# A change to a kernel

A Trainium2 kernel in raw Bass. Each change is traced through the code before it is run; then its result is given, and at the end why.

## The inputs

From the reference program:

~~~python
D_MODEL = 1024
BATCH = 1
SEQ = 256
DEPTH = 1
MIX_WIDTH = D_MODEL
HEAD_DIM = 64
ATTN_WIDTH = MIX_WIDTH // 2
N_Q_HEADS = ATTN_WIDTH // HEAD_DIM
N_KV_HEADS = 2
KV_GROUP = N_Q_HEADS // N_KV_HEADS
KV_WIDTH = N_KV_HEADS * HEAD_DIM
WINDOW = 128
ATTN_BLOCK = 128
LRU_WIDTH = MIX_WIDTH - ATTN_WIDTH
LRU_BLOCKS = 8
LRU_BLOCK_W = LRU_WIDTH // LRU_BLOCKS
CONV_WIDTH = 4
LRU_C = 8.0
IN_SPLITS = [ATTN_WIDTH, ATTN_WIDTH + KV_WIDTH, ATTN_WIDTH + 2 * KV_WIDTH, ATTN_WIDTH + 2 * KV_WIDTH + LRU_WIDTH]
IN_COLS = ATTN_WIDTH + 2 * KV_WIDTH + 2 * LRU_WIDTH
N_EXPERTS = 32
TOP_K = 4
D_EXPERT = D_MODEL
SWIGLU_LIMIT = 7.0
SWIGLU_ALPHA = 1.702
MOE_BLOCK = 256
EPS = 1e-6
DEPTH_2 = 2
GRID_W = 64
ROPE_THETA = 10000.0
Q_BLOCK = 128
MLA_HEADS = 8
MLA_Q_LORA = 256
MLA_KV_LORA = 128
MLA_NOPE = 64
MLA_ROPE = 32
MLA_V = 64
MLA_QK = MLA_NOPE + MLA_ROPE
GQA_HEADS = 8
GQA_KV_HEADS = 2
GQA_HEAD_DIM = 64
POOL_WINDOWS = (2, 4, 8, 16)
POOL_GROUPS = 4
POOL_GROUP = 128
CONV_W = 3
def setup_inputs(seed=0):
    out = dict(first_inputs(seed))
    for name, value in second_inputs(seed + 1).items():
        if name != "x":
            out[name + "_2"] = value
    return out
def setup_inputs(seed=0):
    import zlib
    import numpy as np
    out = dict(_drawn_inputs(seed))
    spreads = {}
    factors = {'b_rg_a': 8.0,
     'b_rg_x': 8.0,
     'sinks': 8.0,
     'b_router': 3.63,
     'b_gu': 6.686,
     'b_down': 8.0,
     'mla_q_norm_g_2': 6.686,
     'mla_q_head_g_2': 7.095,
     'mla_k_head_g_2': 6.75,
     'gqa_q_head_g_2': 8.0,
     'gqa_k_head_g_2': 8.0,
     'ffn_conv_b_2': 5.591}
    for name, (base, spread) in spreads.items():
        noise = np.random.default_rng([zlib.crc32(name.encode()), seed]).standard_normal(out[name].shape)
        drawn = base * np.exp(spread * noise) if base else spread * noise
        out[name] = __import__('jax').numpy.asarray(drawn.astype(out[name].dtype))
    for name, factor in factors.items():
        out[name] = (out[name] * factor).astype(out[name].dtype)
    return out
~~~

## The kernel

This version passes the check below. Parts that the changes do not touch are left out, as marked.

~~~python
from contextlib import ExitStack
import numpy as np
import concourse.bass as bass
from concourse import mybir
F32 = mybir.dt.float32
I32 = mybir.dt.int32
U32 = mybir.dt.uint32
ALU = mybir.AluOpType
ACT = mybir.ActivationFunctionType
AX = mybir.AxisListType
P = 128
T = 256
TT = T // P
D = 1024
DT = D // P
EPS = 1e-6
HD = 64
NH = 8
NE = 32
TOPK = 4
NL = 2
MQ = 96
FF = 2816
FT = FF // P
POOLS = (2, 4, 8, 16)
PAD = 8
NEG = -1.0e30
FEW = 64
LIMIT, ALPHA = 7.0, 1.702
RING = 24576
LRING = 16384
HEAP = 21600
STOP = None
LCH = {"act": 1, "dve": 117, "pool": 17, "expert": 8}
class Signal:
    def __init__(self, sem, per=0):
        self.sem, self.per = sem, per
    def at(self, count, run=None):
        return count if run is None else run * self.per + count
class Chain:
    def __init__(self, eng, raised, run=None):
        self.eng, self.raised, self.run, self.n = eng, raised, run, 0
    def mark(self, ins):
        self.n += 1
        ins.then_inc(self.raised.sem, 1)
    def settle(self):
        self.eng.wait_ge(self.raised.sem, self.raised.at(self.n, self.run))
    def step(self, ins):
        self.mark(ins)
        self.settle()
class Fills:
    def __init__(self, order, nbanks, first=0):
        self.order, self.nbanks, self.first = order, nbanks, first
        self.index = {name: n for n, (name, _) in enumerate(order)}
        self.count = {"act": 0, "dve": 0}
        self.drain = []
        for _, who in order:
            self.count[who] += 1
            self.drain.append((who, self.count[who]))
    def bank(self, name):
        return self.first + self.index[name] % self.nbanks
    def full(self, name):
        return self.index[name] + 1
    def before(self, name):
        n = self.index[name] - self.nbanks
        return self.drain[n] if n >= 0 else None
class Stream:
    def __init__(self, pieces, words, again=False):
        self.names = [n for n, _ in pieces]
        self.at, self.over = {}, {}
# ... lines 71 to 85 left out
    def here(self, name):
        return [self.names[i] for i in self.over[name] if i >= 0]
class Arrivals:
    def __init__(self, signals, dmas):
        self.where, count = {}, [0] * len(signals)
        for n, (name, k) in enumerate(dmas):
            i = n % len(signals)
            count[i] += 16 * k
            self.where[name] = (signals[i], count[i])
        for sig, c in zip(signals, count):
            sig.per = c
    def sem(self, name):
        return self.where[name][0].sem
    def here(self, name, run=None):
        sig, count = self.where[name]
        return sig.sem, sig.at(count, run)
def constants():
# ... lines 103 to 111 left out
    parts["slots"] = np.tile(np.arange(T, dtype=float), (P, 1))
    parts["experts"] = np.tile(np.arange(NE, dtype=float), (P, 1))
    def rope(rot):
        rows = T // 64
        row = np.repeat(np.arange(rows, dtype=np.float32), 64)
        col = np.tile(np.arange(64, dtype=np.float32), rows)
        n = rot // 4
        inv = (np.float32(10000.0) ** (-np.arange(n, dtype=np.float32) / np.float32(n))).astype(np.float32)
        ang = np.concatenate([row[:, None] * inv, col[:, None] * inv], 1).astype(np.float32)
        return np.cos(ang).T, np.sin(ang).T
    def swap(n, base, half):
        m = np.zeros((P, P))
        for r in range(n):
            q = (r - base) % (2 * half) if r >= base else None
            partner = r if q is None else (r + half if q < half else r - half)
            m[partner, r] = 1.0
        return m
    c, s = rope(HD)
    parts["swap_g"] = swap(P, 0, HD // 2)
    parts["cos_g"] = np.concatenate([c, c, c, c], 0)
    parts["sin_g"] = np.concatenate([-s, s, -s, s], 0)
    c, s = rope(32)
    z = np.zeros((32, T))
    parts["swap_m"] = swap(MQ, 64, 16)
    parts["cos_m"] = np.concatenate([z + 1, z + 1, c, c, z], 0)
    parts["sin_m"] = np.concatenate([z, z, -s, s, z], 0)
    t = np.arange(T)
    inv = [1.0 / (np.clip(t + w - w // 2, 0, T) - np.clip(t - w // 2, 0, T)) for w in POOLS]
    parts["mean"] = np.tile(np.concatenate(inv), (P, 1))
    at, off = {}, 0
    for k, v in parts.items():
        at[k] = (off, v.shape[1])
        off += v.shape[1]
    return np.concatenate(list(parts.values()), 1).astype(np.float32), at
VEC1 = {"b_ada": 48, "c": 8, "g_mix": 8, "conv_w": 16, "conv_b": 4, "b_rg_a": 4, "b_rg_x": 4, "lam": 4,
        "g_attn": 4, "g_lru": 4, "g_ffn": 8, "g_final": 8, "sinks": 8, "b_router": 32, "b_gu": NE * 16}
VEC2 = {"attn_norm": 8, "q_norm": 2, "kv_norm": 1, "q_head": 1, "k_head": 1, "gq_head": 1, "gk_head": 1,
        "pool_scale": 4, "ffn_norm": 8, "conv_w": 3 * 2 * FT, "conv_b": 2 * FT}
def columns(table):
    at, off = {}, 0
    for k, n in table.items():
        at[k] = (off, n)
        off += n
    return at, off
def build(nc, dram, out, stop=None):
    ctx = ExitStack()
    CAT = dram["const_at"]
    V1, V1N = columns(VEC1)
    V2, V2N = columns(VEC2)
    CN = dram["consts"].shape[1]
    def sb(name, shape, dt=F32):
        return ctx.enter_context(nc.sbuf_tensor(name, shape, dt))
    def signal(name, per=0):
        return Signal(ctx.enter_context(nc.semaphore(name)), per)
    with ctx:
        ring = sb("ring", [P, RING])
        heap = sb("heap", [P, HEAP])
        xT = sb("xT", [P, DT, T])
        consts = sb("consts_sb", [P, CN])
        vec1 = sb("vec1", [P, V1N])
        vec2_all = sb("vec2_all", [P, NL, V2N])
        vec2 = sb("vec2", [P, V2N])
        counts_i = sb("counts_i", [1, NE + 1], I32)
        psum = [ctx.enter_context(nc.psum_tensor(f"bank{b}", [P, 512], F32))[:, :] for b in range(8)]
        def const(name, n=None):
            o, w = CAT[name]
            return consts[:, o:o + (n or w)]
        def v1(name, i=None):
            o, w = V1[name]
            return vec1[:, o:o + w] if i is None else vec1[:, o + i:o + i + 1]
        def v2(name, i=None):
            o, w = V2[name]
            return vec2[:, o:o + w] if i is None else vec2[:, o + i:o + i + 1]
        class Carve:
            def __init__(self, spare=False):
                self.areas = [[heap, 0, HEAP]] + ([[ring, LRING, RING]] if spare else [])
            def __call__(self, *shape):
                n = int(np.prod(shape))
                for a in self.areas:
                    if a[1] + n <= a[2]:
                        ap = a[0][:, a[1]:a[1] + n]
                        a[1] += n
                        break
                else:
                    raise ValueError(f"no room for {shape}")
                if len(shape) == 2:
                    return ap.rearrange("p (a b) -> p a b", a=shape[0])
                if len(shape) == 3:
                    return ap.rearrange("p (a b c) -> p a b c", a=shape[0], b=shape[1])
                return ap
        mixer = [(f"ada{j}", 8 * 512) for j in range(4)] + [("w_q", 8 * 512), ("w_kv", 8 * 384), ("w_xr", 8 * 512),
                 ("w_xg", 8 * 512)] + [(f"ada{j}", 8 * 512) for j in range(4, 12)] \
            + [("w_o0", 8 * 512), ("w_o1", 8 * 512), ("w_route", 8 * NE)]
        mix_stream = Stream(mixer, RING)
        MIX_LAST = {**{f"ada{j}": f"ad{j // 4}" for j in range(12)}, "w_q": "q1", "w_kv": "v", "w_xr": "xr1", "w_xg": "xg1",
                    "w_o0": "mo1", "w_o1": "mo3", "w_route": "rt"}
        EXPERT = [(f"gu{j}", 8 * 2 * 256) for j in range(4)] + [(f"dn{j}", 2 * D) for j in range(4)]
        exp_stream = Stream(EXPERT, RING)
        layer = [("w_lat", 8 * 416), ("w_gq", 8 * 512), ("w_gkv", 8 * 384), ("w_pool", 8 * 512), ("w_uq", 2 * 768),
                 ("w_ukv", 1024), ("pool_w", 4 * P)] + [(f"gate{j}", 8 * 3 * 256) for j in range(4)] \
            + [(f"br{b}", 4 * D) for b in range(3)] + [(f"wo{j}", 8 * 512) for j in range(2)] \
            + [(f"up{j}", 8 * 2 * 256) for j in range(FT // 2)] + [(f"down{j}", FT * 256) for j in range(4)]
        lay_stream = Stream(layer, LRING, again=True)
        LAY_LAST = {"w_lat": "ckv", "w_gq": "gq1", "w_gkv": "gv", "w_pool": "po1", "w_uq": "uq3", "w_ukv": "uv1",
                    "pool_w": "pl1", **{f"gate{j}": f"ga{3 * j + 2}" for j in range(4)},
                    **{f"br{b}": f"br3{b}" for b in range(3)}, **{f"wo{j}": f"wo{2 * j + 1}" for j in range(2)},
                    **{f"up{j}": f"up{2 * j + 1}" for j in range(FT // 2)}, **{f"down{j}": f"dn{j}" for j in range(4)}}
        def piece(stream, name, a, b=None):
            o = stream.at[name]
            ap = ring[:, o:o + stream.size[name]]
            return ap.rearrange("p (k n) -> p k n", k=a) if b is None else \
                ap.rearrange("p (k g n) -> p k g n", k=a, g=b)
# ... lines 224 to 257 left out
        lru_d = xr[:, :, 3:3 + T]
        b_down = heap[0:NE, 19800:19800 + D]
        assert take.areas[0][1] <= 19800, take.areas
        MIXFILLS = Fills([("ss1", "dve"), ("ad0", "act"), ("at0", "dve"), ("q0", "act"), ("q1", "act"), ("kd", "act"), ("v", "act"),
# ... lines 262 to 267 left out
                         + [(f"mo{i}", "dve") for i in range(4)]
                         + [("ss2", "dve"), ("rt", "dve"), ("rank", "dve"), ("ht0", "act"), ("ht1", "act"),
                            ("ht2", "act"), ("ht3", "act"), ("gT", "act")], 8)
        mix_full = signal("mix_full")
# ... lines 272 to 274 left out
        zeroed = signal("zeroed")
        sq_ready, var_ready, std_ready = signal("sq_ready"), signal("var_ready"), signal("std_ready")
        h_ready = signal("h_ready")
        negmax_ready, exp_ready = signal("negmax_ready"), signal("exp_ready")
# ... lines 279 to 301 left out
        expert_end = take_e.areas[0][1]
        router_at = HEAP - TT * 320
        assert expert_end <= router_at, (expert_end, router_at)
        router = heap[:, router_at:HEAP].rearrange("p (a b) -> p a b", a=TT)
        lg, top8, place, gexp, gsum = (router[:, :, 0:32], router[:, :, 32:40], router[:, :, 40:48],
                                       router[:, :, 48:52], router[:, :, 52:54])
# ... lines 308 to 326 left out
        xin_ready = signal("xin_ready")
        take = Carve(spare=True)
        L = {}
        L["h"] = take(DT, T)
# ... lines 331 to 366 left out
        LF = Fills(order, 8)
# ... lines 368 to 373 left out
        S = {name: signal(f"l_{name}", per) for name, per in {
# ... lines 375 to 380 left out
        def gu_out(w, s, f):
            if w == FEW:
                return psum[2 + s % 2][:, 0:4 * w].rearrange("p (g f w) -> p g f w", g=2, f=2)[:, :, f, :]
            if w == T:
                return psum[2 * (s % 2) + f].rearrange("p (g w) -> p g w", g=2)
            return psum[s][:, 2 * w * f:2 * w * (f + 1)].rearrange("p (g w) -> p g w", g=2)
        def tiles_of(bank, w, x, first, parts):
            for a in range(2):
                last = nc.tensor.matmul(bank[0:parts, T * a:T * (a + 1)], w, x[0:parts, first + a, :],
                                        start=True, stop=True)
            return last
        block = ctx.enter_context(nc.Block())
        @block.sync
        def _(sp):
            sp.dma_start(xT[:, :, :], dram["xT"].rearrange("(k p) t -> p k t", p=P)).then_inc(small_in.sem, 16)
            sp.dma_start(vec1[:, :], dram["vec1"]).then_inc(small_in.sem, 16)
            sp.dma_start(consts[:, :], dram["consts"]).then_inc(small_in.sem, 16)
# ... lines 398 to 430 left out
            if stop == "mix":
                sp.wait_ge(x1_ready.sem, 1)
                sp.dma_start(out.rearrange("(k p) t -> p k t", p=P), xT[:, :, :]).then_inc(out_stored.sem, 16)
                sp.wait_ge(out_stored.sem, 16)
                return
# ... lines 436 to 448 left out
            def after_mixer(name):
                lo = exp_stream.at[name]
                return mix_full.sem, max(MIXFILLS.full(MIX_LAST[m]) for m, w in mixer
                                         if mix_stream.at[m] < lo + exp_stream.size[name] and mix_stream.at[m] + w > lo)
            def after_expert(e):
                def free(name):
                    j = int(name[2])
                    if name.startswith("gu"):
                        return gu_full.sem, gu_full.at(j + 1, e)
                    return (dn_used.sem, dn_used.at(j + 1, e)) if j < 3 else (y_full.sem, y_full.at(2, e))
                return free
# ... lines 460 to 462 left out
            if stop == "moe":
                sp.wait_ge(xin_ready.sem, 8)
                sp.dma_start(out.rearrange("(k p) t -> p k t", p=P), xT[:, :, :]).then_inc(out_stored.sem, 16)
                sp.wait_ge(out_stored.sem, 16)
                return
# ... lines 468 to 536 left out
            sp.wait_ge(S["x4"].sem, NL * S["x4"].per)
            sp.dma_start(out.rearrange("(k p) t -> p k t", p=P), xT[:, :, :]).then_inc(out_stored.sem, 16)
            sp.wait_ge(out_stored.sem, 16)
        @block.tensor
        def _(pe):
            mm = nc.tensor.matmul
            def product(outp, w, x, nk):
                for k in range(nk):
                    last = mm(outp, w(k), x(k), start=k == 0, stop=k == nk - 1)
                return last
            def opened(fills, drained, name, run=None):
                b = fills.before(name)
                if b:
                    pe.wait_ge(drained[b[0]].sem, drained[b[0]].at(b[1], run))
                return psum[fills.bank(name)]
            def halves(bank, parts=P):
                return bank[0:parts, :].rearrange("p (a b) -> p a b", a=2)
            ident = const("ident")
            pe.wait_ge(small_in.sem, 7 * 16)
            def mix(name):
                return opened(MIXFILLS, mix_drained, name)
            pe.wait_ge(sq_ready.sem, 1)
            b = mix("ss1")
            product(b[:, 0:T], lambda k: const("ones"), lambda k: sq[:, k, :], DT).then_inc(mix_full.sem, 1)
# ... lines 561 to 591 left out
            for h in range(NH):
                b = mix(f"s{h}")
                r = slice(HD * (h % 2), HD * (h % 2) + HD)
                mm(b[:, 0:P], qT[r, h // 2, 0:P], kT[r, h // 4, 0:P], start=True, stop=True)
                mm(b[:, P:3 * P], qT[r, h // 2, P:T], kT[r, h // 4, :], start=True, stop=True) \
                    .then_inc(mix_full.sem, 1)
            pe.wait_ge(conv_ready.sem, 1)
            w = w_rg
            for g in range(2):
                for i in range(2):
                    b = halves(mix(f"rg{2 * g + i}"))
                    for a in range(2):
                        t = 2 * i + a
                        for r in (slice(0, HD), slice(HD, P)):
                            last = mm(b[r, a, :], w[r, 4 * g + t, :], xc[r, t, :], start=True, stop=True)
                    last.then_inc(mix_full.sem, 1)
            modulation(1)
            pe.wait_ge(probs_ready.sem, 1)
            for h in range(NH):
# ... lines 611 to 614 left out
                if h % 2:
                    b = mix(f"o{h // 2}")
                    for g in (h - 1, h):
# ... lines 618 to 620 left out
                        pt = pT[:, g % 2, :]
                        mm(b[r, 0:P], vtok[:, 0, kv], pt[:, 0:P], start=True, stop=True)
                        mm(b[r, P:T], vtok[:, 0, kv], pt[:, P:2 * P], start=True, stop=False)
                        last = mm(b[r, P:T], vtok[:, 1, kv], pt[:, 2 * P:3 * P], start=False, stop=True)
                    last.then_inc(mix_full.sem, 1)
            modulation(2)
# ... lines 627 to 639 left out
            if stop == "mix":
                return
            pe.wait_ge(sq_ready.sem, 2)
            b = mix("ss2")
            product(b[:, 0:T], lambda k: const("ones"), lambda k: sq[:, k, :], DT).then_inc(mix_full.sem, 1)
            pe.wait_ge(h_ready.sem, 16)
            pe.wait_ge(*mix_in.here("w_route"))
            w = piece(mix_stream, "w_route", 8)
            b = mix("rt")
            for t in range(TT):
                last = product(b[:, NE * t:NE * (t + 1)], lambda k: h2T[:, k, P * t:P * (t + 1)],
# ... lines 651 to 653 left out
            b = mix("rank")
            mm(b[:, 0:NE], const("earlier"), chosen[:, 0, :], start=True, stop=True)
            mm(b[:, NE:2 * NE], const("ones"), chosen[:, 0, :], start=True, stop=False)
            mm(b[:, NE:2 * NE], const("earlier"), chosen[:, 1, :], start=False, stop=True)
            mm(b[0:1, 64:96], const("ones", 1), chosen[:, 0, :], start=True, stop=False)
            mm(b[0:1, 64:96], const("ones", 1), chosen[:, 1, :], start=False, stop=True).then_inc(mix_full.sem, 1)
            for i in range(4):
                b = mix(f"ht{i}")
# ... lines 662 to 669 left out
            last.then_inc(mix_full.sem, 1)
            acc = [psum[4 + d // 2][:, T * (d % 2):T * (d % 2) + T] for d in range(DT)]
            pe.wait_ge(mix_drained["act"].sem, MIXFILLS.count["act"])
            pe.wait_ge(mix_drained["dve"].sem, MIXFILLS.count["dve"])
            for d in range(DT):
                mm(acc[d], b_down[:, P * d:P * (d + 1)], gateT[0:NE, :], start=d % 2 == 0, stop=False,
                   skip_group_check=True)
            pe.wait_ge(slots_ready.sem, 2)
            def gather(tile, c):
                for d in range(DT):
                    last = product(psum[2 + d // 4][:, P * (d % 4):P * (d % 4 + 1)],
                                   lambda t: htok[:, t, P * d:P * (d + 1)], lambda t: c[:, t, P * tile:P * (tile + 1)], TT)
                return last
            def gather_next(e):
                pe.wait_ge(pick_ready.sem, pick_ready.at(2, e))
                gather(0, pick).then_inc(xg_full.sem, 1)
            def expert(e, w):
# ... lines 687 to 691 left out
                for t in range(TT):
                    for j in range(js):
                        last = nc.tensor.transpose(psum[0][:, T * j + P * t:T * j + P * (t + 1)],
                                                   pickg[:, t, FEW + P * j:FEW + P * (j + 1)], ident)
                last.then_inc(sg_full.sem, 1)
                pe.wait_ge(sg_drained.sem, sg_drained.at(1, e))
                def xg_w(k):
                    return xgT[:, :, k, :] if js == 2 else xgT[:, 0, k, :]
# ... lines 700 to 711 left out
                for j in range(js):
                    pe.wait_ge(gu_drained.sem, gu_drained.at(2 if w < T else 3 + j, e))
                    for k in range(DT):
# ... lines 715 to 718 left out
                        for half in range(2):
                            last = mm(psum[2 * j + half], hid_w[:, k, P * j:P * (j + 1)],
                                      wt[:, k % 2, 512 * half:512 * (half + 1)], start=k == 0, stop=k == DT - 1)
                            if k == DT - 1 and js == 1:
# ... lines 723 to 730 left out
                for j in range(js):
                    for d in range(DT):
                        if js == 1 and d % 4 == 0:
                            pe.wait_ge(y_drained.sem, y_drained.at(1 + d // 4, e))
                        if js == 2 and d == 0:
                            pe.wait_ge(y_drained.sem, y_drained.at(1 + j, e))
                        last = mm(acc[d], y_sb[:, j, P * d:P * (d + 1)], sgT[:, j, :], start=False, stop=True,
                                  skip_group_check=True)
                last.then_inc(combined.sem, 1)
            def expert_few(e):
                both = (slice(0, FEW), slice(FEW, P))
                def gate_up(s):
                    pe.wait_ge(exp_in[f"gu{s}"].sem, 2 * exp_in[f"gu{s}"].at(16, e))
                    wt = piece(exp_stream, f"gu{s}", 8, 2)
                    for k in range(DT):
                        for f in range(2):
                            last = mm(psum[s % 2][both[f], 0:2 * P], xgT[:, 0, k, 0:FEW], wt[:, k, :, P * f:P * (f + 1)],
                                      start=k == 0, stop=k == DT - 1)
                    last.then_inc(gu_full.sem, 1)
                def turn(s):
                    pe.wait_ge(gu_taken.sem, gu_taken.at(s + 1, e))
                    if s >= 2:
                        pe.wait_ge(gu_drained.sem, gu_drained.at(s - 1, e))
                    for g in range(2):
                        last = nc.tensor.transpose(psum[2 + s % 2][:, P * g:P * (g + 1)], pre_tok[:, s % 2, g, :], ident)
                    last.then_inc(turned_full.sem, 1)
                pe.wait_ge(xg_drained.sem, xg_drained.at(1, e))
                gate_up(0)
                for s in range(1, 4):
                    gate_up(s)
                    turn(s - 1)
                for f in range(2):
                    for t in range(TT):
                        last = nc.tensor.transpose(psum[0][:, T * f + P * t:T * f + P * (t + 1)],
                                                   pickg[:, t, FEW * (1 - f):FEW * (1 - f) + P], ident)
                last.then_inc(sg_full.sem, 1)
                turn(3)
                for k in range(DT):
                    if k % 2 == 0:
                        pe.wait_ge(exp_in[f"dn{k // 2}"].sem, exp_in[f"dn{k // 2}"].at(16, e))
                        pe.wait_ge(hid_ready.sem, hid_ready.at(k // 2 + 1, e))
                    wt = piece(exp_stream, f"dn{k // 2}", 2)[:, k % 2, :].rearrange("p (c f n) -> p c f n", f=2, n=P)
                    for f in range(2):
                        last = mm(psum[1][both[f], :], hid[:, FEW * k:FEW * (k + 1)], wt[:, :, f, :],
                                  start=k == 0, stop=k == DT - 1)
                        if k == DT - 1:
                            last.then_inc(y_full.sem, 1)
                    if k % 2 and k < DT - 1:
                        last.then_inc(dn_used.sem, 1)
                gather_next(e)
                pe.wait_ge(sg_drained.sem, sg_drained.at(1, e))
                for c in range(DT // 2):
                    if c % 2 == 0:
                        pe.wait_ge(y_drained.sem, y_drained.at(1 + c // 2, e))
                    last = mm(psum[4 + c], y_sb[:, 0, P * c:P * (c + 1)], sgT.rearrange("p a b -> p (a b)"), start=False,
                              stop=True, skip_group_check=True)
                last.then_inc(combined.sem, 1)
            pe.wait_ge(pick_ready.sem, 1)
            gather(0, pick).then_inc(xg_full.sem, 1)
            with pe.Fori(0, NE) as e:
                n = pe.value_load(counts_i[0:1, bass.ds(e, 1)], min_val=0, max_val=T)
                with pe.If(n > P):
                    expert(e, T)
                with pe.Else():
                    with pe.If(n > FEW):
                        expert(e, P)
                    with pe.Else():
                        expert_few(e)
            pe.wait_ge(xg_drained.sem, xg_drained.at(1, NE))
            pe.wait_ge(sq_ready.sem, 3)
            product(psum[0][:, 0:T], lambda k: const("ones"), lambda k: hT[:, k, :], DT).then_inc(fin_full.sem, 1)
            if stop == "moe":
                return
            with pe.Fori(0, NL) as l:
                def lay(name):
                    return opened(LF, lay_drained, name, l)
                def arrived(name):
                    pe.wait_ge(*lay_in.here(name, l))
                def tiles(name, w, cols, x, nk=DT, parts=P):
                    b = halves(lay(name), parts)
                    for a in range(2):
                        c = cols + parts * a
                        last = product(b[:, a, :], lambda k: w[:, k, c:c + parts], x, nk)
                    last.then_inc(lay_full.sem, 1)
                def squares(name, ones, x, groups, parts=P):
                    b = halves(lay(name), parts)
                    for a, (o, nk) in enumerate(groups):
                        last = product(b[:, a, :], lambda k: ones, lambda k: x[0:parts, o + k, :], nk)
                    last.then_inc(lay_full.sem, 1)
                def done(sig, n=1):
                    pe.wait_ge(S[sig].sem, S[sig].at(n, l))
                def drained_act(name):
                    pe.wait_ge(lay_drained["act"].sem, lay_drained["act"].at(LF.drain[LF.index[name]][1], l))
                h = lambda k: L["h"][:, k, :]
                def gates(n):
                    if n % 3 == 0:
                        arrived(f"gate{n // 3}")
                    w = piece(lay_stream, f"gate{n // 3}", 8, 3)
                    b = halves(lay(f"ga{n}"))
                    for a in range(2):
                        last = product(b[:, a, :], lambda k: w[:, k, n % 3, P * a:P * (a + 1)], h, DT)
                    last.then_inc(lay_full.sem, 1)
                done("sq1")
                b = lay("ss1")
                product(b[:, 0:T], lambda k: const("ones"), lambda k: L["sq"][:, k, :], DT).then_inc(lay_full.sem, 1)
                done("h1")
                arrived("w_lat")
                w = piece(lay_stream, "w_lat", 8)
                tiles("cq", w, 0, h)
                b = halves(lay("ckv"))
# ... lines 841 to 874 left out
                for i in range(4):
                    b = halves(lay(f"uk{i}"))
                    for a in range(2):
                        last = mm(b[0:HD, a, :], w[:, 2 * i + a, 0:HD], L["ckv"], start=True, stop=True)
                    last.then_inc(lay_full.sem, 1)
                for t in range(TT):
                    b = lay(f"uv{t}")
                    mm(b[:, :].rearrange("p (a b) -> p a b", a=NH), L["ckv"][:, P * t:P * (t + 1)], w[:, :, HD:P],
                       start=True, stop=True).then_inc(lay_full.sem, 1)
                done("gn")
                for i in range(2):
# ... lines 886 to 890 left out
                for i in range(2):
                    b = halves(lay(f"pl{i}"))
                    for a in range(2):
                        last = mm(b[:, a, :], w[:, 2 * i + a, :], L["pool"][:, 2 * i + a, PAD:PAD + T],
                                  start=True, stop=True)
                    last.then_inc(lay_full.sem, 1)
                gates(2)
# ... lines 898 to 914 left out
                for i in range(2 * NH + 2):
                    if i < 2 * NH:
# ... lines 917 to 928 left out
                        for a in range(2):
                            last = mm(b[:, a, :], q[:, P * a:P * (a + 1)], k, start=True, stop=True)
                        last.then_inc(lay_full.sem, 1)
                    if 1 <= i <= 2 * NH:
# ... lines 933 to 942 left out
                    if i >= 3 and i % 2:
                        b = lay(f"o_{att[i - 3]}")
                        for g in (i - 3, i - 2):
# ... lines 946 to 948 left out
                            for st in range(2):
                                v = L["mv"][:, st, HD * n:HD * (n + 1)] if att[g][0] == "m" else \
                                    L["gv"][:, st, HD * (n // 4):HD * (n // 4 + 1)]
                                last = mm(b[r, 0:T], v, L["pT"][:, g % 4, T * st:T * (st + 1)],
                                          start=st == 0, stop=st == 1)
                        last.then_inc(lay_full.sem, 1)
# ... lines 955 to 984 left out
        def _(act):
# ... lines 986 to 988 left out
            def full(name):
                act.wait_ge(mix_full.sem, MIXFILLS.full(name))
                return psum[MIXFILLS.bank(name)]
            def out_of(name, dst, src=None, func=ACT.Copy, **kw):
                b = full(name)
                f(dst, b[:, :].rearrange("p (a b) -> p a b", a=2) if src is None else src(b), func, **kw) \
                    .then_inc(mix_drained["act"].sem, 1)
            f(sq[:, :, :], xT[:, :, :], ACT.Square).then_inc(sq_ready.sem, 1)
            act.wait_ge(var_ready.sem, 1)
            f(rstd[:, 0, :], rstd[:, 0, :], ACT.Sqrt).then_inc(std_ready.sem, 1)
# ... lines 999 to 1032 left out
            for h in range(NH):
                b = full(f"pt{h}")
                f(pT[:, h % 2, :], b[:, 0:384], ACT.Copy).then_inc(mix_drained["act"].sem, 1)
                if h % 2:
                    out_of(f"o{h // 2}", attnT[:, h // 2, :], lambda b: b[:, 0:T])
# ... lines 1038 to 1050 left out
            act.wait_ge(x1_ready.sem, 1)
            f(sq[:, :, :], xT[:, :, :], ACT.Square).then_inc(sq_ready.sem, 1)
            act.wait_ge(var_ready.sem, 2)
            f(rstd[:, 0, :], rstd[:, 0, :], ACT.Sqrt).then_inc(std_ready.sem, 1)
# ... lines 1055 to 1060 left out
            b = full("gT")
            f(gateT[0:NE, :], b[0:NE, 0:T], ACT.Copy).then_inc(mix_drained["act"].sem, 1)
            act.wait_ge(slots_ready.sem, 2)
            def gathered(e):
                act.wait_ge(xg_full.sem, xg_full.at(1, e))
                for i in range(2):
                    ins = f(xgT[:, 0, 4 * i:4 * i + 4, :], psum[2 + i].rearrange("p (a b) -> p a b", a=4), ACT.Copy)
                ins.then_inc(xg_drained.sem, 1)
            def expert(e, w):
# ... lines 1070 to 1076 left out
                for j in range(js):
                    if js == 2:
                        act.wait_ge(y_full.sem, y_full.at(j + 1, e))
                    for half in range(2):
                        if js == 1:
                            act.wait_ge(y_full.sem, y_full.at(half + 1, e))
                        ins = f(y_sb[:, j, 512 * half:512 * (half + 1)], psum[2 * j + half], ACT.Copy)
                        if js == 1:
                            ins.then_inc(y_drained.sem, 1)
                    if js == 2:
                        ins.then_inc(y_drained.sem, 1)
            def expert_few(e):
                def gates(s):
                    act.wait_ge(pre_ready.sem, pre_ready.at(s + 1, e))
                    o = 512 * (s % 2)
                    f(act_s[:, o:o + 2 * FEW], act_g[:, o:o + 2 * FEW], ACT.Sigmoid, scale=ALPHA).then_inc(sig_ready.sem, 1)
                for s in range(4):
                    act.wait_ge(gu_full.sem, gu_full.at(s + 1, e))
                    if s >= 2:
                        act.wait_ge(turned_full.sem, turned_full.at(s - 1, e))
                    f(pre_tok[:, s % 2, :, :], psum[s % 2][:, 0:2 * P].rearrange("p (a b) -> p a b", a=2), ACT.Copy) \
                        .then_inc(gu_taken.sem, 1)
                    if s:
                        gates(s - 1)
                gates(3)
                act.wait_ge(y_full.sem, y_full.at(2, e))
                for half in range(2):
                    f(y_sb[:, 0, T * half:T * (half + 1)], psum[1][:, T * half:T * (half + 1)], ACT.Copy) \
                        .then_inc(y_drained.sem, 1)
            gathered(0)
            with act.Fori(0, NE) as e:
                n = act.value_load(counts_i[0:1, bass.ds(e, 1)], min_val=0, max_val=T)
                with act.If(n > P):
                    expert(e, T)
                with act.Else():
                    with act.If(n > FEW):
                        expert(e, P)
                    with act.Else():
                        expert_few(e)
                gathered(e + 1)
            act.wait_ge(x2_ready.sem, 8)
            f(hT, xT[:, :, :], ACT.Square).then_inc(sq_ready.sem, 1)
            act.wait_ge(var_ready.sem, 3)
            f(rstd[:, 0, :], rstd[:, 0, :], ACT.Sqrt).then_inc(std_ready.sem, 1)
            if stop == "moe":
                return
            act.wait_ge(xin_ready.sem, 8)
            with act.Fori(0, NL) as l:
                a = Chain(act, l_achain, l)
                def full(name):
                    act.wait_ge(lay_full.sem, lay_full.at(LF.full(name), l))
                    return psum[LF.bank(name)]
                def own(name):
                    act.wait_ge(lay_drained["act"].sem, lay_drained["act"].at(LF.drain[LF.index[name]][1], l))
                def out_of(name, dst, src=None, func=ACT.Copy, **kw):
                    b = full(name)
                    f(dst, b[:, :].rearrange("p (a b) -> p a b", a=2) if src is None else src(b), func, **kw) \
                        .then_inc(lay_drained["act"].sem, 1)
                def ready(sig, n=1):
                    act.wait_ge(S[sig].sem, S[sig].at(n, l))
                def two(b):
                    return b.rearrange("p (a b) -> p a b", a=2)
                def gates(n):
                    o = 8 * (n % 3) + 2 * (n // 3)
                    out_of(f"ga{n}", L["gates"][:, o:o + 2, :], func=ACT.Tanh, scale=0.5)
                ready("vecs")
                f(L["sq"], xT[:, :, :], ACT.Square).then_inc(S["sq1"].sem, 1)
                ready("var1")
                f(L["rs"][:, 0, :], L["rs"][:, 0, :], ACT.Sqrt).then_inc(S["std1"].sem, 1)
                out_of("cq", L["cq"])
                b = full("ckv")
                f(L["ckv"], b[:, 0:T], ACT.Copy)
                f(L["krope"][64:96, :], b[64:96, T:2 * T], ACT.Copy).then_inc(lay_drained["act"].sem, 1)
                out_of("gq0", L["gq"][:, 0:2, :])
                out_of("gq1", L["gq"][:, 2:4, :])
                out_of("gk", L["gk"])
                out_of("gv", L["gv"], lambda b: two(b)[:, :, 0:P])
                out_of("po0", L["pool"][:, 0:2, PAD:PAD + T])
                out_of("po1", L["pool"][:, 2:4, PAD:PAD + T])
                ready("lvar")
                f(L["rs"][:, 0:2, :], L["rs"][:, 0:2, :], ACT.Sqrt).then_inc(S["lstd"].sem, 1)
# ... lines 1158 to 1165 left out
                own("ckv")
                f(L["mk"][64:96, :, :], L["krope"][64:96, :].unsqueeze(1).to_broadcast([32, NH, T]), ACT.Copy) \
                    .then_inc(S["krope"].sem, 1)
                own("uq3")
# ... lines 1170 to 1204 left out
                ready("x3")
                f(L["sq"], xT[:, :, :], ACT.Square).then_inc(S["sq2"].sem, 1)
                ready("var2")
                f(L["rs"][:, 0, :], L["rs"][:, 0, :], ACT.Sqrt).then_inc(S["std2"].sem, 1)
# ... lines 1209 to 1222 left out
        def _(dve):
# ... lines 1224 to 1226 left out
            def full(name):
                dve.wait_ge(mix_full.sem, MIXFILLS.full(name))
                return psum[MIXFILLS.bank(name)]
            def taken(ins):
                ins.then_inc(mix_drained["dve"].sem, 1)
            def own(name):
                dve.wait_ge(mix_drained["dve"].sem, MIXFILLS.drain[MIXFILLS.index[name]][1])
            def variance(name, dst, n, ready):
                taken(v.tensor_scalar(dst, full(name)[:, 0:T], 1.0 / n, EPS, ALU.mult, ALU.add))
                own(name)
                v.reciprocal(dst, dst).then_inc(ready.sem, 1)
# ... lines 1238 to 1254 left out
            def modulation(r):
                b = full(f"at{r}").rearrange("p (b g n) -> p g b n", b=4, g=4)[:, :, :, 0]
                taken(v.tensor_tensor(modT[:, 16 * r:16 * r + 16].rearrange("p (g b) -> p g b", g=4), b,
                                      v1("b_ada")[:, 16 * r:16 * r + 16].rearrange("p (g b) -> p g b", g=4), ALU.add))
            def modulated(scale, shift, dst, r, ready):
                for k in range(DT):
                    d.mark(v.scalar_tensor_tensor(out=dst[:, k, :], in0=xT[:, k, :], scalar=scale[:, k:k + 1], in1=r,
                                                  op0=ALU.mult, op1=ALU.mult))
                d.settle()
                for k in range(DT):
                    v.tensor_scalar(dst[:, k, :], dst[:, k, :], modT[:, shift + k:shift + k + 1], None, ALU.add) \
                        .then_inc(ready.sem, 1)
# ... lines 1267 to 1281 left out
            d.mark(v.tensor_scalar(stat[:, 1, :, :], stat[:, 0, :, :], -1.0, None, ALU.mult))
            v.tensor_tensor(stat[:, 3, :, :], sinks, stat[:, 0, :, :], ALU.subtract).then_inc(negmax_ready.sem, 1)
            dve.wait_ge(conv_base.sem, 1)
            dve.wait_ge(zeroed.sem, 1)
# ... lines 1286 to 1338 left out
            for i in range(4):
                b = full(f"mo{i}")
                for a in range(2):
                    k = 2 * i + a
                    ins = v.scalar_tensor_tensor(out=xT[:, k, :], in0=b[:, T * a:T * (a + 1)],
                                                 scalar=modT[:, 16 + k:17 + k], in1=xT[:, k, :],
                                                 op0=ALU.mult, op1=ALU.add)
                    if a:
# ... lines 1347 to 1355 left out
            modulated(scale2, 24, h2T, rstd[:, 0, :], h_ready)
            b = full("rt")
            taken(v.tensor_tensor(lg, b[:, 0:2 * NE].rearrange("p (a b) -> p a b", a=2),
                                  v1("b_router").unsqueeze(1).to_broadcast([P, TT, NE]), ALU.add))
            own("rt")
            for t in range(TT):
                d.mark(v.max(top8[:, t, :], lg[:, t, :]))
# ... lines 1363 to 1410 left out
            def select(e):
                for t in range(TT):
                    v.tensor_scalar(pick[:, t, :], const("slots"), slot[:, t, bass.ds(e, 1)], None, ALU.is_equal)
                for t in range(TT):
                    ins = v.tensor_scalar(pickg[:, t, FEW:FEW + T], const("slots"), slot[:, t, bass.ds(e, 1)],
                                          gate_of[:, t, bass.ds(e, 1)], ALU.is_equal, ALU.mult)
                return ins
            v.memset(pickg[:, :, 0:FEW], 0.0)
            select(0).then_inc(pick_ready.sem, 1)
            def expert(e, w):
                c = Chain(dve, e_chain, e)
                full = turned_full if w == FEW else gu_full
                def combining(js):
                    dve.wait_ge(sg_full.sem, sg_full.at(1, e))
                    ins = v.tensor_copy(sgT[:, 0:js, :], psum[0][:, 0:T * js].rearrange("p (a b) -> p a b", a=js))
                    if w == T:
                        for i in range(2):
                            ins = v.tensor_copy(xgT[:, 1, 4 * i:4 * i + 4, :], psum[2 + i].rearrange("p (a b) -> p a b", a=4))
                    ins.then_inc(sg_drained.sem, 1)
                if w > FEW:
                    combining(w // P)
                def part(buf, s):
                    return buf[:, 512 * (s % 2):512 * (s % 2) + 2 * w].rearrange("p (a b) -> p a b", a=2)
                def finish(s):
                    dve.wait_ge(sig_ready.sem, sig_ready.at(s + 1, e))
                    c.step(v.tensor_tensor(part(act_s, s), part(act_s, s), part(act_g, s), ALU.mult))
                    v.tensor_tensor(hid[:, 2 * w * s:2 * w * (s + 1)].rearrange("p (a b) -> p a b", a=2), part(act_s, s),
                                    part(act_u, s), ALU.mult).then_inc(hid_ready.sem, 1)
                for s in range(4):
                    dve.wait_ge(full.sem, full.at(s + 1, e))
                    for g, buf in ((0, act_g), (1, act_u)):
                        for i in range(2):
                            ins = v.tensor_scalar(part(buf, s)[:, i, :], gu_out(w, s, i)[:, g, :],
                                                  v1("b_gu")[:, bass.ds(16 * e + (8 * g + 2 * s + i), 1)], LIMIT,
                                                  ALU.add, ALU.min)
                            if i:
                                ins.then_inc((gu_drained if g else pre_ready).sem, 1)
                    if s:
                        finish(s - 1)
                    dve.wait_ge(gu_drained.sem, gu_drained.at(s + 1, e))
                    c.step(v.tensor_scalar(part(act_u, s), part(act_u, s), -LIMIT, 1.0, ALU.max, ALU.add))
                finish(3)
                if w == FEW:
                    combining(2)
                assert c.n == LCH["expert"], ("expert", c.n)
            with dve.Fori(0, NE) as e:
                n = dve.value_load(counts_i[0:1, bass.ds(e, 1)], min_val=0, max_val=T)
                with dve.If(n > P):
                    expert(e, T)
                with dve.Else():
                    with dve.If(n > FEW):
                        expert(e, P)
                    with dve.Else():
                        expert(e, FEW)
                dve.wait_ge(sg_full.sem, sg_full.at(1, e))
                select(e + 1).then_inc(pick_ready.sem, 1)
            dve.wait_ge(combined.sem, combined.at(1, NE - 1))
            for k in range(DT):
                v.scalar_tensor_tensor(out=xT[:, k, :], in0=psum[4 + k // 2][:, T * (k % 2):T * (k % 2) + T],
                                       scalar=modT[:, 40 + k:41 + k], in1=xT[:, k, :], op0=ALU.mult, op1=ALU.add) \
                    .then_inc(x2_ready.sem, 1)
            dve.wait_ge(fin_full.sem, 1)
            c = Chain(dve, fin_chain)
            c.step(v.tensor_scalar(rstd[:, 0, :], psum[0][:, 0:T], 1.0 / D, EPS, ALU.mult, ALU.add))
            v.reciprocal(rstd[:, 0, :], rstd[:, 0, :]).then_inc(var_ready.sem, 1)
            dve.wait_ge(std_ready.sem, 3)
            for k in range(DT):
                v.scalar_tensor_tensor(out=xT[:, k, :], in0=xT[:, k, :], scalar=v1("g_final", k), in1=rstd[:, 0, :],
                                       op0=ALU.mult, op1=ALU.mult).then_inc(xin_ready.sem, 1)
            if stop == "moe":
                return
            dve.wait_ge(xin_ready.sem, 8)
            with dve.Fori(0, NL) as l:
                c = Chain(dve, l_dchain, l)
                def full(name):
                    dve.wait_ge(lay_full.sem, lay_full.at(LF.full(name), l))
                    return psum[LF.bank(name)]
                def taken(ins):
                    ins.then_inc(lay_drained["dve"].sem, 1)
                def own(name):
                    dve.wait_ge(lay_drained["dve"].sem, lay_drained["dve"].at(LF.drain[LF.index[name]][1], l))
                def out_act(name):
                    dve.wait_ge(lay_drained["act"].sem, lay_drained["act"].at(LF.drain[LF.index[name]][1], l))
                def ready(sig, n=1):
                    dve.wait_ge(S[sig].sem, S[sig].at(n, l))
                def two(b):
                    return b.rearrange("p (a b) -> p a b", a=2)
                def mean(dst, src, n):
                    return v.tensor_scalar(dst, src, 1.0 / n, EPS, ALU.mult, ALU.add)
                def scaled(dst, g, r, **kw):
                    return v.scalar_tensor_tensor(out=dst, in0=dst, scalar=g, in1=r, op0=ALU.mult, op1=ALU.mult)
                v.tensor_copy(vec2[:, :], vec2_all[:, bass.ds(l, 1), :].rearrange("p a b -> p (a b)")) \
                    .then_inc(S["vecs"].sem, 1)
                ready("vecs")
                taken(mean(L["rs"][:, 0, :], full("ss1")[:, 0:T], D))
                own("ss1")
                v.reciprocal(L["rs"][:, 0, :], L["rs"][:, 0, :]).then_inc(S["var1"].sem, 1)
                ready("std1")
                for k in range(DT):
                    ins = v.scalar_tensor_tensor(out=L["h"][:, k, :], in0=xT[:, k, :], scalar=v2("attn_norm", k),
                                                 in1=L["rs"][:, 0, :], op0=ALU.mult, op1=ALU.mult)
                ins.then_inc(S["h1"].sem, 1)
# ... lines 1513 to 1604 left out
                for i in range(4):
                    taken(v.scalar_tensor_tensor(out=xT[:, 2 * i:2 * i + 2, :], in0=two(full(f"wo{i}")), scalar=0.5,
                                                 in1=xT[:, 2 * i:2 * i + 2, :], op0=ALU.mult, op1=ALU.add))
                own("wo3")
                c.mark(v.tensor_copy(L["stat"][:, 0, 0:1], L["stat"][:, 0, 1:2]))
# ... lines 1610 to 1614 left out
                for k in range(DT):
                    ins = v.scalar_tensor_tensor(out=L["h"][:, k, :], in0=xT[:, k, :], scalar=v2("ffn_norm", k),
                                                 in1=L["rs"][:, 0, :], op0=ALU.mult, op1=ALU.mult)
                ins.then_inc(S["h2"].sem, 1)
# ... lines 1619 to 1642 left out
                for i in range(4):
                    taken(v.tensor_tensor(xT[:, 2 * i:2 * i + 2, :], two(full(f"dn{i}")), xT[:, 2 * i:2 * i + 2, :],
                                          ALU.add))
                own("dn3")
# ... lines 1647 to 1650 left out
        def _(pool):
# ... lines 1652 to 1658 left out
            pool.wait_ge(pads_zero.sem, 1)
            with pool.Fori(0, NL) as l:
                c = Chain(pool, l_pchain, l)
                def out_act(name):
                    pool.wait_ge(lay_drained["act"].sem, lay_drained["act"].at(LF.drain[LF.index[name]][1], l))
                out_act("po1")
                n = T + 2 * PAD
                for i, w in enumerate(POOLS):
# ... lines 1667 to 1677 left out
                    c.step(g.tensor_tensor(dst[:, 0:T], src[:, o:o + T], const("mean")[:, T * i:T * (i + 1)], ALU.mult))
                    ins = g.tensor_tensor(x[:, PAD:PAD + T], dst[:, 0:T], x[:, PAD:PAD + T], ALU.subtract)
                    if i == 3:
                        ins.then_inc(S["mixed"].sem, 1)
# ... lines 1682 to 1684 left out
def tiled(a):
    a = np.asarray(a)
    return np.moveaxis(a.reshape(-1, P), 1, 0)
def kernel(**inputs):
# ... lines 1689 to 1701 left out
    def rows(v, reps):
        v = np.concatenate([v] * reps)[:P]
        return np.concatenate([v, v[:P - len(v)]])[:, None]
# ... lines 1705 to 1729 left out
    for name, a in sent.items():
        arrays[f"in_{name}"] = np.ascontiguousarray(a)
        dram[name] = nc.dram_tensor(f"in_{name}", a.shape, F32, kind="ExternalInput").ap()
    out = nc.dram_tensor("out_xT", (D, T), F32, kind="ExternalOutput").ap()
# ... lines 1734 to 1737 left out
~~~

## The check

Each version is built for the chip and then run in the instruction-level simulator with its race detector on. The run must end, and the outputs must be finite and agree with the reference within bounds. A version can fail by a data race, a semaphore race, a deadlock, NaN or inf, wrong values, a read of memory that it has not written, or a refusal by the build. The simulator fills memory that was never written with NaN and refuses most reads of bytes that still belong to an earlier tile.

## Change 1, to the kernel above

~~~diff
--- before.py
+++ after.py
@@ -165,13 +165,17 @@
         return Signal(ctx.enter_context(nc.semaphore(name)), per)
     with ctx:
         ring = sb("ring", [P, RING])
-        heap = sb("heap", [P, HEAP])
         xT = sb("xT", [P, DT, T])
         consts = sb("consts_sb", [P, CN])
         vec1 = sb("vec1", [P, V1N])
         vec2_all = sb("vec2_all", [P, NL, V2N])
         vec2 = sb("vec2", [P, V2N])
         counts_i = sb("counts_i", [1, NE + 1], I32)
+        with nc.sbuf_tensor("heap", [P, HEAP], F32) as heap:
+            pass
+        spacer = sb("spacer", [P, 12000])
+        rt = sb("rt", [P, T], mybir.dt.float32r)
+        rt2 = sb("rt2", [P, T], mybir.dt.float32r)
         psum = [ctx.enter_context(nc.psum_tensor(f"bank{b}", [P, 512], F32))[:, :] for b in range(8)]
         def const(name, n=None):
             o, w = CAT[name]
@@ -798,6 +802,8 @@
                         expert_few(e)
             pe.wait_ge(xg_drained.sem, xg_drained.at(1, NE))
             pe.wait_ge(sq_ready.sem, 3)
+            mm(psum[1][:, 0:T], rt[:, 0:P], rt[:, :], start=True, stop=False)
+            mm(psum[1][:, 0:T], rt[:, 0:P], rt2[:, :], start=False, stop=True)
             product(psum[0][:, 0:T], lambda k: const("ones"), lambda k: hT[:, k, :], DT).then_inc(fin_full.sem, 1)
             if stop == "moe":
                 return
@@ -1115,6 +1121,7 @@
                         expert_few(e)
                 gathered(e + 1)
             act.wait_ge(x2_ready.sem, 8)
+            f(rt[:, :], xT[:, 0, :], ACT.Copy)
             f(hT, xT[:, :, :], ACT.Square).then_inc(sq_ready.sem, 1)
             act.wait_ge(var_ready.sem, 3)
             f(rstd[:, 0, :], rstd[:, 0, :], ACT.Sqrt).then_inc(std_ready.sem, 1)
@@ -1469,6 +1476,7 @@
                 v.scalar_tensor_tensor(out=xT[:, k, :], in0=psum[4 + k // 2][:, T * (k % 2):T * (k % 2) + T],
                                        scalar=modT[:, 40 + k:41 + k], in1=xT[:, k, :], op0=ALU.mult, op1=ALU.add) \
                     .then_inc(x2_ready.sem, 1)
+            v.tensor_tensor(rt2[:, :], xT[:, 0, :], rt[:, :].bitcast(F32), ALU.subtract)
             dve.wait_ge(fin_full.sem, 1)
             c = Chain(dve, fin_chain)
             c.step(v.tensor_scalar(rstd[:, 0, :], psum[0][:, 0:T], 1.0 / D, EPS, ALU.mult, ALU.add))
~~~

### Trace

1. Hunks in order.
 - Allocation: `heap` moves behind `counts_i` into a `with nc.sbuf_tensor(...)` that closes at once. `spacer` [P, 12000] F32, then `rt` and `rt2` [P, 256] float32r, are allocated after it.
 - PE, after the expert loop: two matmuls into `psum[1][:, 0:T]`, reading `rt` and `rt2`.
 - ACT, after `x2_ready` 8: `f(rt[:, :], xT[:, 0, :], ACT.Copy)`, with no increment.
 - DVE, after the eight `x2_ready` writes: `v.tensor_tensor(rt2[:, :], xT[:, 0, :], rt[:, :].bitcast(F32), ALU.subtract)`, with no increment.

2. Does the allocation fit? `heap` is 21600 * 4 = 86400 bytes per partition and its size is unchanged, so the peak during the `with` equals the old set. Afterwards 48000 + 1024 + 1024 = 50048 bytes are held, fewer than the 86400 released. No new peak arises.

3. What do the new buffers cover? If the allocator hands back the released bytes, `spacer` takes heap columns 0:12000, `rt` 12000:12256 and `rt2` 12256:12512. `spacer` is never accessed. `Carve` still slices the Python handle `heap`, whose bytes are used throughout. Which carved buffer lies at columns 12000:12512 is in left-out lines, so neither a clash with `hT` nor its absence can be shown. Whether the builder objects to a handle used after its context closes is not shown either. `router` starts at 21600 - 640 = 20960, clear of both buffers.

4. Are the operands legal? The matmuls contract 128 partitions, stationary 128 columns, moving 256, with a 1024-byte output in one bank. Both operands are float32r in SBUF and the output is F32 PSUM. Their writers, ACT and DVE, give float32r outputs in SBUF. The subtraction reads `rt` through a four-byte bitcast, so size and alignment hold. The printed lines show no refusal here.

5. Is `psum[1]` free when PE writes it? PE first waits `xg_drained.at(1, NE)`. That increment comes from `gathered(NE)` on ACT, issued after the last expert's `y_sb` copies out of banks 0 to 3; ACT is strict FIFO. DVE reads of gate/up banks precede `hid_ready`, which the down products need. Between the two new matmuls, `start=True` then `start=False` form one group on one bank. `product` next goes to bank 0, so it does not clear bank 1's bits. The bank is sound.

6. Is `rt` ready for PE? ACT writes it without a signal, then issues `f(hT, xT..., ACT.Square).then_inc(sq_ready.sem, 1)`; PE waits `sq_ready` 3. The signal hangs on the following ACT instruction, so it covers `rt` only through ACT's in-order completion. The Trainium skill's ScalarE page does not plainly state completion order across two such instructions. This edge is left open, and a stronger one must be checked.

7. Is `rt` ready for DVE? Trace the end of the loop. DVE waits `combined.at(1, NE - 1)`, then for k = 0 writes `xT[:, 0, :]` and raises `x2_ready` to 1; k = 3 raises it to 4; k = 7 raises it to 8. The next DVE instruction is the subtraction. ACT begins its copy only after `act.wait_ge(x2_ready.sem, 8)`, that is, after the k = 7 update completes. The subtraction reads `rt` with no wait on `sq_ready` or any other ACT signal in front of it. DVE's next wait, `fin_full` 1, comes after the read. Thus the ACT write of `rt` and the DVE read of `rt` are both released by the same DVE progress and ordered in neither direction. No earlier ACT write of `rt` exists under that name. This is an unordered write and read of the same SBUF bytes on every schedule.

8. Is `rt2` ready for PE? The second matmul waits only through `sq_ready` 3, which follows from ACT. ACT depends on DVE up to `x2_ready` 8, one instruction before the subtraction. DVE's write of `rt2` carries no increment and PE waits on none after it. This is a second unordered pair: DVE write against PE read.

9. Does the subtraction's other input hold? `xT[:, 0, :]` was written by DVE at k = 0 with seven DVE instructions between. The VectorE page says one intervening op removed the stale read in its measurement, so on a chip this is likely the mildest pair.

10. Does any of this alter the output? `psum[1]` columns 0:256 from the new group are read by no printed line before the layer loop refills the bank, so values would probably survive. Stale bytes in `rt` could be odd numbers, but they reach only `rt2` and bank 1. No wait was removed, and no new wait was added, so no deadlock follows.

11. Weighing: the `rt` pair of step 7 is certain and met first; the `rt2` pair of step 8 is certain and follows. The reuse of heap bytes is a possible further conflict, and a builder refusal of the closed handle is a small remainder. The forecast is a data race reported on `rt` between ACT's copy and DVE's subtraction.

Verdict before the run: it fails with a data race (chance of passing: 4 in 100).

### Result

The version read memory that it had not written, or went out of bounds.

~~~text
RuntimeError: Attempt to read data for sbuf tensor rt (id: 15) accessed memory that's potentially conflicting with
  - heap (line 174, 
~~~

## Trying a fix

The message, cut after "heap (line 174,", refuses a read of rt because its bytes potentially conflict with heap; id 15 belongs to rt. The changed `with nc.sbuf_tensor("heap", ...)` ends at `pass`, so its 86400 bytes per partition are released. `spacer` can then take columns 0:12000, `rt` 12000:12256 and `rt2` 12256:12512, while `Carve` and `router` still use heap throughout. Heap can stay allocated until the block is emitted, with rt and rt2 on bytes of their own; the 48000-byte, never accessed spacer then has to go. Moving the offset only would still overlap heap. The same patch must supply the missing orders of steps 7 and 8: ACT's copy before DVE's subtraction, and that subtraction before the PE read. Increments on both writers supply them directly.

~~~diff
--- before.py
+++ after.py
@@ -166,4 +166,5 @@
     with ctx:
         ring = sb("ring", [P, RING])
+        heap = sb("heap", [P, HEAP])
         xT = sb("xT", [P, DT, T])
         consts = sb("consts_sb", [P, CN])
@@ -172,9 +173,7 @@
         vec2 = sb("vec2", [P, V2N])
         counts_i = sb("counts_i", [1, NE + 1], I32)
-        with nc.sbuf_tensor("heap", [P, HEAP], F32) as heap:
-            pass
-        spacer = sb("spacer", [P, 12000])
         rt = sb("rt", [P, T], mybir.dt.float32r)
         rt2 = sb("rt2", [P, T], mybir.dt.float32r)
+        rt_ready = signal("rt_ready")
         psum = [ctx.enter_context(nc.psum_tensor(f"bank{b}", [P, 512], F32))[:, :] for b in range(8)]
         def const(name, n=None):
@@ -803,4 +802,5 @@
             pe.wait_ge(xg_drained.sem, xg_drained.at(1, NE))
             pe.wait_ge(sq_ready.sem, 3)
+            pe.wait_ge(rt_ready.sem, 2)
             mm(psum[1][:, 0:T], rt[:, 0:P], rt[:, :], start=True, stop=False)
             mm(psum[1][:, 0:T], rt[:, 0:P], rt2[:, :], start=False, stop=True)
@@ -1122,5 +1122,5 @@
                 gathered(e + 1)
             act.wait_ge(x2_ready.sem, 8)
-            f(rt[:, :], xT[:, 0, :], ACT.Copy)
+            f(rt[:, :], xT[:, 0, :], ACT.Copy).then_inc(rt_ready.sem, 1)
             f(hT, xT[:, :, :], ACT.Square).then_inc(sq_ready.sem, 1)
             act.wait_ge(var_ready.sem, 3)
@@ -1477,5 +1477,7 @@
                                        scalar=modT[:, 40 + k:41 + k], in1=xT[:, k, :], op0=ALU.mult, op1=ALU.add) \
                     .then_inc(x2_ready.sem, 1)
-            v.tensor_tensor(rt2[:, :], xT[:, 0, :], rt[:, :].bitcast(F32), ALU.subtract)
+            dve.wait_ge(rt_ready.sem, 1)
+            v.tensor_tensor(rt2[:, :], xT[:, 0, :], rt[:, :].bitcast(F32), ALU.subtract) \
+                .then_inc(rt_ready.sem, 1)
             dve.wait_ge(fin_full.sem, 1)
             c = Chain(dve, fin_chain)
~~~

Heap no longer shares bytes with rt or rt2. ACT raises `rt_ready` to 1, DVE waits for it and raises it to 2, and PE waits for 2, so no wait forms a cycle. The main risk is space: ring and heap alone take 184704 bytes per partition, and rt and rt2 add 2048 beside a constants table whose full width is not printed. A refusal for want of room is a serious possibility. Chance of passing: 55 in 100.

The patched version was refused by the build.

~~~text
AssertionError: ran out of SBUF while allocating tensor rt (dt.float32r[128, 256]); need 1024B, have 700B (base=228644, top=229344)
  line 1744, in kernel: build(nc, dram, out, STOP)
  line 175, in build: rt = sb("rt", [P, T], mybir.dt.float32r)
  line 163, in sb: return ctx.enter_context(nc.sbuf_tensor(name, shape, dt))
~~~

### A second try, on top of the first

The first fault's cause stands: the try put heap on bytes of its own, and its patch fell short on space, as its forecast feared. The build stops at rt, before any run. Base 228644 and top 229344 leave 700 bytes per partition; rt asks for 256 * 4 = 1024, and rt2 would ask for as much again. Both must therefore fit in 700. The stationary side needs only `rt[:, 0:P]`, which is 512 bytes. The moving side can pass through rt2 in sixteen 16-column pieces, with rounded part and remainder side by side: 32 * 4 = 128 bytes, 640 in all. Reuse of rt2 needs a PE-to-ACT signal, and the pieces must precede PE's wait for `sq_ready` 3, which ACT raises after them. Shrinking HEAP instead would move `router` towards `b_down`.

~~~diff
--- before.py
+++ after.py
@@ -173,7 +173,7 @@
         vec2 = sb("vec2", [P, V2N])
         counts_i = sb("counts_i", [1, NE + 1], I32)
-        rt = sb("rt", [P, T], mybir.dt.float32r)
-        rt2 = sb("rt2", [P, T], mybir.dt.float32r)
-        rt_ready = signal("rt_ready")
+        rt = sb("rt", [P, P], mybir.dt.float32r)
+        rt2 = sb("rt2", [P, 32], mybir.dt.float32r)
+        rt_ready, rt_used = signal("rt_ready"), signal("rt_used")
         psum = [ctx.enter_context(nc.psum_tensor(f"bank{b}", [P, 512], F32))[:, :] for b in range(8)]
         def const(name, n=None):
@@ -801,8 +801,10 @@
                         expert_few(e)
             pe.wait_ge(xg_drained.sem, xg_drained.at(1, NE))
+            for i in range(T // 16):
+                pe.wait_ge(rt_ready.sem, 2 * i + 3)
+                mm(psum[1][:, 16 * i:16 * i + 16], rt[:, 0:P], rt2[:, 0:16], start=True, stop=False)
+                mm(psum[1][:, 16 * i:16 * i + 16], rt[:, 0:P], rt2[:, 16:32], start=False, stop=True) \
+                    .then_inc(rt_used.sem, 1)
             pe.wait_ge(sq_ready.sem, 3)
-            pe.wait_ge(rt_ready.sem, 2)
-            mm(psum[1][:, 0:T], rt[:, 0:P], rt[:, :], start=True, stop=False)
-            mm(psum[1][:, 0:T], rt[:, 0:P], rt2[:, :], start=False, stop=True)
             product(psum[0][:, 0:T], lambda k: const("ones"), lambda k: hT[:, k, :], DT).then_inc(fin_full.sem, 1)
             if stop == "moe":
@@ -1122,5 +1124,9 @@
                 gathered(e + 1)
             act.wait_ge(x2_ready.sem, 8)
-            f(rt[:, :], xT[:, 0, :], ACT.Copy).then_inc(rt_ready.sem, 1)
+            f(rt[:, :], xT[:, 0, 0:P], ACT.Copy).then_inc(rt_ready.sem, 1)
+            for i in range(T // 16):
+                if i:
+                    act.wait_ge(rt_used.sem, i)
+                f(rt2[:, 0:16], xT[:, 0, 16 * i:16 * i + 16], ACT.Copy).then_inc(rt_ready.sem, 1)
             f(hT, xT[:, :, :], ACT.Square).then_inc(sq_ready.sem, 1)
             act.wait_ge(var_ready.sem, 3)
@@ -1477,7 +1483,8 @@
                                        scalar=modT[:, 40 + k:41 + k], in1=xT[:, k, :], op0=ALU.mult, op1=ALU.add) \
                     .then_inc(x2_ready.sem, 1)
-            dve.wait_ge(rt_ready.sem, 1)
-            v.tensor_tensor(rt2[:, :], xT[:, 0, :], rt[:, :].bitcast(F32), ALU.subtract) \
-                .then_inc(rt_ready.sem, 1)
+            for i in range(T // 16):
+                dve.wait_ge(rt_ready.sem, 2 * i + 2)
+                v.tensor_tensor(rt2[:, 16:32], xT[:, 0, 16 * i:16 * i + 16], rt2[:, 0:16].bitcast(F32), ALU.subtract) \
+                    .then_inc(rt_ready.sem, 1)
             dve.wait_ge(fin_full.sem, 1)
             c = Chain(dve, fin_chain)
~~~

The two tensors take 512 + 128 = 640 of the 700 bytes. For piece i, ACT raises `rt_ready` to 2i + 2, DVE to 2i + 3, and PE then raises `rt_used` to i + 1, on which ACT reuses rt2. PE needs `sq_ready` only afterwards, so no wait closes a cycle. Remaining risks are a later SBUF allocation in a left-out line and a build rule on the narrow float32r operands; both seem small beside the closed shortage. Chance of passing: 83 in 100.

The patched version passed the check.

The patched version passes in the simulator; it was not run on a chip. It cures both the shared bytes and the missing orders. It gives up `spacer` and the full-width `rt` and `rt2`, and its one rt2 buffer makes ACT wait for PE before each piece after the first. The first try's "Moving the offset only would still overlap heap" is too broad: an offset of 21600 columns or more clears heap, but lacks room.

## Why change 1 failed

The deciding rule is the check's: most reads of bytes that still belong to an earlier tile are refused. Shared bytes become `rt`'s data only at its first write, `f(rt[:, :], xT[:, 0, :], ACT.Copy)`. DVE's subtraction had no wait that placed it after that write, so it could find heap's data. PE's read of `rt` came after `sq_ready` 3, which ACT raises behind its copy, so the refused read is likely DVE's; the message names no instruction. ACT's write of `hT` also lies between the copy and PE's read, and the columns of `hT` are in left-out lines, so PE's read is not ruled out: a heap write there would make the bytes heap's again. Before the change, heap stayed allocated in the `ExitStack` and neither read existed.

The second run showed a separate limit: tensors that are held together must all fit in the partition, and the change had found its room only by releasing heap.

On a chip the missing order is real: the overview page says engines run in parallel and synchronize only through semaphores. `rt2` could get stale values. By the printed lines they reach only bank 1, whose result nothing printed reads, so harm to the output is not shown.

The trace in hindsight. Step 7 found the right pair but called it only "an unordered write and read of the same SBUF bytes". It did not ask whose bytes DVE would find first. Step 3 had the answer half built, and step 11 reduced it to "a possible further conflict" and forecast a race report on `rt`. The printed `with ... pass`, the still used `heap` handle and the check's rule allowed a sharper forecast: a refused read. Step 10 named "Stale bytes in `rt`" and treated them only as odd numbers, never as a refusal. It also weighed the output without the writes of `rt` and `rt2`, which can land on heap's bytes; what heap holds there at that point is in left-out lines.

Step 2 compared the new set with the old peak and did not ask whether the new tensors would fit once heap stayed allocated. The second run showed that they do not. Step 6 left the ACT completion edge open; the patched version gives ACT's copy its own increment, so nothing there rests on that edge. Step 8's fault on `rt2` was real by the code, but it was not the one reported; in the patched version DVE's increment and PE's wait order that pair.

To carry over. When a new tensor is allocated after another's context has closed while the old handle is still written, find the first read of the new name and the wait that puts it after the new name's first write; without that wait this checker may report the earlier tensor's data before any race. Look too for a write through the old handle between that first write and any read, since it can give the bytes back to the old tensor even where the wait is present. Then ask whether the new tensor would fit if the old one stayed allocated.
